# A change to a kernel

A Trainium2 kernel in raw Bass. Each change is traced through the code before it is run; then its result is given, and at the end why.

## The inputs

From the reference program:

~~~python
D_MODEL = 1024
BATCH = 1
SEQ = 1024
DEPTH = 1
DEC_BATCH = 1
DEC_SEQ = 64
PAST_LEN = 2048
CHUNK = 64
NH_A = 4
D_A = 1024
DH_A = D_A // NH_A
D_B = 1024
CONV_W = 31
D_FF = 2816
FFN_CONV_W = 3
EPS = 1e-6
SPLITS = [D_A, 2 * D_A, 3 * D_A, 4 * D_A, 4 * D_A + NH_A, 4 * D_A + 2 * NH_A, 4 * D_A + 2 * NH_A + 2 * D_B]
N_IN = 4 * D_A + 2 * NH_A + 2 * D_B + 2 * D_MODEL
kernel_name = 'mlstm_conformer_hybrid_stream'
_drawn_inputs = setup_inputs
def setup_inputs(seed: int = 0) -> dict:
    key = jax.random.key(seed)
    ks = jax.random.split(key, 32)
    nrm = jax.random.normal
    f32 = jnp.float32
    def gain(k, shape):
        return 1.0 + 0.05 * nrm(k, shape, f32)
    return {
        'x_prompt': nrm(ks[0], (BATCH, SEQ, D_MODEL), f32),
        'x_sample': nrm(ks[1], (DEC_BATCH, DEC_SEQ, D_MODEL), f32),
        'state_mlstm_C': 0.05 * nrm(ks[2], (DEPTH, DEC_BATCH, NH_A, DH_A, DH_A), f32),
        'state_mlstm_n': 0.1 * nrm(ks[3], (DEPTH, DEC_BATCH, NH_A, DH_A), f32),
        'state_mlstm_m': jax.random.uniform(ks[4], (DEPTH, DEC_BATCH, NH_A), f32, 0.0, 2.0),
        'cache_conv': 0.5 * nrm(ks[5], (DEPTH, DEC_BATCH, CONV_W - 1, D_B), f32),
        'cache_ffn_conv': nrm(ks[6], (DEPTH, DEC_BATCH, FFN_CONV_W - 1, 2 * D_FF), f32),
        'norm_mix_pre': gain(ks[7], (DEPTH, D_MODEL)),
        'norm_mix_post': gain(ks[8], (DEPTH, D_MODEL)),
        'norm_ffn_pre': gain(ks[9], (DEPTH, D_MODEL)),
        'norm_ffn_post': gain(ks[10], (DEPTH, D_MODEL)),
        'w_in': nrm(ks[11], (DEPTH, D_MODEL, N_IN), f32) * D_MODEL ** -0.5,
        'b_i': 0.1 * nrm(ks[12], (DEPTH, NH_A), f32),
        'b_f': jnp.linspace(3.0, 6.0, NH_A, dtype=f32)[None, :] + 0.1 * nrm(ks[13], (DEPTH, NH_A), f32),
        'mlstm_norm': gain(ks[14], (DEPTH, D_A)),
        'w_proj_a': nrm(ks[15], (DEPTH, D_A, D_MODEL), f32) * D_A ** -0.5,
        'conv_dw': nrm(ks[16], (DEPTH, CONV_W, D_B), f32) * CONV_W ** -0.5,
        'conv_b': 0.02 * nrm(ks[17], (DEPTH, D_B), f32),
        'conv_ln_g': gain(ks[18], (DEPTH, D_B)),
        'conv_ln_b': 0.02 * nrm(ks[19], (DEPTH, D_B), f32),
        'w_proj_b': nrm(ks[20], (DEPTH, D_B, D_MODEL), f32) * D_B ** -0.5,
        'b_proj_b': 0.02 * nrm(ks[21], (DEPTH, D_MODEL), f32),
        'b_merge': 0.1 * nrm(ks[22], (DEPTH, 2 * D_MODEL), f32),
        'w_out': nrm(ks[23], (DEPTH, D_MODEL, D_MODEL), f32) * D_MODEL ** -0.5,
        'w_up': nrm(ks[24], (DEPTH, D_MODEL, 2 * D_FF), f32) * D_MODEL ** -0.5,
        'ffn_dw': nrm(ks[25], (DEPTH, FFN_CONV_W, 2 * D_FF), f32) * FFN_CONV_W ** -0.5,
        'ffn_dw_b': 0.02 * nrm(ks[26], (DEPTH, 2 * D_FF), f32),
        'w_down': nrm(ks[27], (DEPTH, D_FF, D_MODEL), f32) * D_FF ** -0.5,
    }
def setup_inputs(seed=0):
    import zlib
    import numpy as np
    out = dict(_drawn_inputs(seed))
    spreads = {}
    factors = {'conv_ln_b': 4.615, 'ffn_dw_b': 3.501}
    for name, (base, spread) in spreads.items():
        noise = np.random.default_rng([zlib.crc32(name.encode()), seed]).standard_normal(out[name].shape)
        drawn = base * np.exp(spread * noise) if base else spread * noise
        out[name] = __import__('jax').numpy.asarray(drawn.astype(out[name].dtype))
    for name, factor in factors.items():
        out[name] = (out[name] * factor).astype(out[name].dtype)
    return out
~~~

## The kernel

This version passes the check below. Parts that the changes do not touch are left out, as marked.

~~~python
from contextlib import ExitStack
import concourse.bass as bass
from concourse import mybir
F32 = mybir.dt.float32
F32R = mybir.dt.float32r
ALU = mybir.AluOpType
ACT = mybir.ActivationFunctionType
P = 128
D = 1024
KB = D // P
SEQ, DEC = 1024, 64
S0 = SEQ
T = S0 + DEC
NC = 3
CH = 368
NH, DH = 4, 256
L = 128
NCHUNK = SEQ // L
NSTEP = NCHUNK + 1
# ... lines 20 to 34 left out
PV = {n: KB * j for j, n in enumerate(("pre", "post", "fpre", "fpost", "mnorm", "convb", "lng", "lnb",
# ... lines 36 to 42 left out
def cut(c, at=0):
# ... lines 44 to 58 left out
XN = 4
# ... lines 60 to 101 left out
while TAPS_SLOT[-1] < NOP * KB:
    TAPS_SLOT.append(min(TAPS_SLOT[-1] + (0 if len(TAPS_SLOT) in (7, 8, 9, 13) else 4 if len(TAPS_SLOT) < 14 else 3), NOP * KB))
# ... lines 104 to 106 left out
def in_slots():
    slots = []
    for r, at in enumerate(WSLOTS):
        slots.append(at)
        if r in SUM_AFTER:
            name, c = SUM_AFTER[r]
            slots.append(((name, 0), c))
# ... lines 114 to 120 left out
def xcut(c):
    return slice(c * XW, (c + 1) * XW)
# ... lines 123 to 130 left out
STEPS = [(h, j) for h in range(NH) for j in range(NSTEP)]
FULL = [s for s, (t, c) in enumerate(SLOTS) if t[0] not in ("mu", "var")]
NTH_FULL = {s: r for r, s in enumerate(FULL)}
STEP_AT = [S_B + 12 + i for i in range(len(STEPS))]
STEP_IN = {at: i for i, at in enumerate(STEP_AT)}
STEPS_END = FULL[STEP_AT[-1] + 3]
def step_at(s, after):
    if s not in NTH_FULL:
        return None
    return STEP_IN.get(NTH_FULL[s] - after)
def step_cols(j):
    return slice(j * L, (j + 1) * L) if j < NCHUNK else slice(T - L, T)
def conv_order(k):
# ... lines 144 to 150 left out
    first = ops[:max(ahead - 1, 0)]
    assert ahead - 1 <= CO
    left = ops[len(first):]
    mixed = []
    for i in range(CE):
        mixed += [("a", i), ("e", i)]
        while left and len(left) * CE > (CE - 1 - i) * (CO - len(first)):
            mixed.append(left.pop(0))
    return [("s", 0)] + first + mixed + [("c", 0), ("c", 1), ("c", 2)]
# ... lines 160 to 202 left out
def pcut(p, at=0):
    return slice(at + XP[p][0], at + XP[p][0] + XP[p][1])
# ... lines 205 to 210 left out
for j_, t_, p_ in PLAIN:
    plains += 2 if p_ == 3 else 1
    PLAIN_EVAC.append(plains)
# ... lines 214 to 232 left out
DH_W = FB // 2 * P
# ... lines 234 to 239 left out
def batch_of(b):
    return max(i for i, first in enumerate(G_BATCH) if first <= b)
# ... lines 242 to 246 left out
for s_, ((kind_, k_), c_) in enumerate(SLOTS):
    evacs += 4 if kind_ == "gate" else 2 if kind_ == "ua" and is_last(s_) else 1
    EVAC_AT.append(evacs)
def build(nc, x, wts, wdn, par, gate_par, c_in, conv_halo, ffn_halo, y_out, c_out, m_out,
# ... lines 251 to 257 left out
    scr_z = nc.dram_tensor("scr_z", (NH, T, DH), F32, kind="Internal").ap()
# ... lines 259 to 261 left out
    scr_neg = nc.dram_tensor("scr_neg", (NH, T), F32, kind="Internal").ap()
# ... lines 263 to 284 left out
    room = Room(at_w)
    fraw, flo, fhi = [], [], []
    for s in range(3):
        flo.append(Room(room.at)(f"flo{s}", [P, 1024], F32R))
        fraw.append(room(f"fraw{s}", [P, 1024]))
        fhi.append(room(f"fhi{s}", [P, 1024], F32R))
    room = Room(at_c)
# ... lines 292 to 298 left out
    mask = room("mask", [P, L])
    gt = room("gt", [P, NSTEP * 16])
    sm = [room(f"sm{s}", [P, 8]) for s in range(2)]
    room.at = max(room.at, at_dead + 8 * XP[0][1])
# ... lines 303 to 312 left out
    room = Room(at_rz + 8 * blk)
    n3, n3lo, n3hi = [], [], []
    for u in range(2):
        n3.append(Room(room.at)(f"n3w{u}", [P, 4, XP[2 * u][1]]))
        n3lo.append(room(f"n3lo{u}", [P, 4, XP[2 * u][1]], F32R))
        n3hi.append(room(f"n3hi{u}", [P, 4, XP[2 * u][1]], F32R))
    assert room.at <= at_rz + 12 * blk
    araw, alo, ahi = [], [], []
    for s in range(N_AS):
        room = Room(at_w + 4096 * ((s + 4) % 6) if s < 6 else at_s + 4096 * (s - 6))
        alo.append(Room(room.at)(f"alo{s}", [P, 512], F32R))
        araw.append(room(f"araw{s}", [P, 512]))
        ahi.append(room(f"ahi{s}", [P, 512], F32R))
# ... lines 326 to 331 stand in the diff
    r_f = room("r_f", [P, T])
    r_t = room("r_t", [P, T])
    row3 = room("row3", [P, T])
    g4 = room("g4", [P, T])
    room = Room(at_rz + 12 * blk)
# ... lines 337 to 340 left out
    assert room.at <= at_w
    room = Room(at_s)
    cb = [room(f"cb{s}", [P, 2, VW]) for s in range(2)]
# ... lines 344 to 352 stand in the diff
    csq = room("csq", [P, AW])
    early = (room.at - at_s) // blk
    assert early >= 5
# ... lines 356 to 367 left out
    room = Room(at_s + KB * blk)
# ... lines 369 to 374 left out
    room = Room(at_rx)
    xraw, xlo, xhi = [], [], []
    for m in range(N_WO, KB):
        xlo.append(Room(room.at)(f"xlo{m}", [P, 1024], F32R))
        xraw.append(room(f"xraw{m}", [P, 1024]))
        xhi.append(room(f"xhi{m}", [P, 1024], F32R))
# ... lines 381 to 386 left out
    for s in range(2):
        ulo.append(Room(at_rx + 16384 * s)(f"ulo{s}", [P, 2048], F32R))
        uraw.append(Room(at_rx + 16384 * s)(f"uraw{s}", [P, 2048]))
        uhi.append(Room(at_rx + 16384 * s + 8192)(f"uhi{s}", [P, 2048], F32R))
        slo.append(Room(at_w + 12288 * s)(f"slo{s}", [P, 1536], F32R))
        sraw.append(Room(at_w + 12288 * s)(f"sraw{s}", [P, 1536]))
        shi.append(Room(at_w + 12288 * s + 6144)(f"shi{s}", [P, 1536], F32R))
    room = Room(at_rx + 32768)
    ub0 = [room("ub00", [P, UBW])]
    ub1 = room("ub1", [P, UBW])
    ub0.append(room("ub01", [P, UBW]))
    cvb = room("cvb", [P, CVW])
    cva = room("cva", [P, CVW])
    t3hi.append(room("t3hi1", [P, 4, XP[2][1]], F32R))
    t3.append(Room(room.at)("t3w1", [P, 4, XP[2][1]]))
    t3lo.append(room("t3lo1", [P, 4, XP[2][1]], F32R))
# ... lines 403 to 407 left out
    for s in range(2):
        room = Room(at_rx + 16384 * s + 4 * FB * P)
        dsq.append(room(f"dsq{s}", [P, DW]))
        dss.append(room(f"dss{s}", [P, DW]))
        drt.append(room(f"drt{s}", [P, DW]))
        assert room.at <= at_rx + 16384 * (s + 1)
    room = Room(at_rx + 32768)
# ... lines 415 to 418 left out
    for at in (at_rz, at_rz + 8 * blk, at_s, at_s + 4 * blk, at_rz + 4 * blk, at_rz + 12 * blk):
        room = Room(at)
        for _ in range(5):
            n = len(graw)
            glo.append(Room(room.at)(f"glo{n}", [P, DW], F32R))
            graw.append(room(f"graw{n}", [P, DW]))
            ghi.append(room(f"ghi{n}", [P, DW], F32R))
        assert room.at <= at + 4 * blk
    with ExitStack() as ctx:
        ps = ctx.enter_context(nc.psum_tensor("ps", [P, 8 * 512], F32))
        def bank(b, a=0, n=512):
            return ps[:, b * 512 + a:b * 512 + a + n]
        def sem(name):
            return ctx.enter_context(nc.semaphore(name))
        par_in = sem("par_in")
        const_in = sem("const_in")
        const_set = sem("const_set")
        half_set = sem("half_set")
        x_in = [sem(f"x_in{i}") for i in range(4 + XN - 2)]
# ... lines 438 to 463 left out
        nb_in = [sem(f"nb_in{s}") for s in range(2)]
# ... lines 465 to 476 left out
        turned_set = sem("turned_set")
# ... lines 478 to 487 left out
        ssq = sem("ssq")
        rs_set = sem("rs_set")
        cupd = sem("cupd")
        zt_set = sem("zt_set")
        zs_set = sem("zs_set")
        z_out = [sem(f"z_out{s}") for s in range(2)]
# ... lines 494 to 551 left out
        g_out = [sem(f"g_out{s}") for s in range(2)]
        gh = sem("gh")
        gl = sem("gl")
        g_free = sem("g_free")
# ... lines 556 to 562 stand in the diff
            def weights(n):
                at = n if n < N_RING else n + KB - N_WO
                sp.dma_start(fraw[wslot(n)][:, :], wts[at]).then_inc(w_in[n % 3], 16)
            def load_x(c):
                for h in range(2):
                    rows = slice(KB + 4 * h, KB + 4 * h + 4)
                    sp.dma_start(fx[:, rows, xcut(c)], x[:, 4 * h:4 * h + 4, xcut(c)]).then_inc(x_in[2 * c + h if c < 2 else c + 2], 16)
# ... lines 570 to 581 left out
            def pair_weights(i, prod):
                kind, k = PAIRS_B[i]
                t, half = {1: (0, 0), 2: (0, 1), 7: (1, 0), 4: (1, 1)}[prod]
                sp.dma_start(araw[aslot(i, prod)][:, :], wts[W_B + 2 * i + t][:, 512 * half:512 * half + 512]).then_inc(a_in[i % 2], 16)
# ... lines 586 to 602 left out
            def store_v1(i):
# ... lines 604 to 607 left out
                else:
# ... lines 609 to 613 left out
                    to = scr_qkv[k, 2 * "kvq".index(kind) + 1]
                sp.dma_start(to, v1[:, :]).then_inc(v1_out, 16)
            def store_v0(i):
# ... lines 617 to 623 left out
                else:
# ... lines 625 to 629 left out
                    to = scr_qkv[k, 2 * "kvq".index(kind)]
# ... lines 631 to 643 left out
                    sp.wait_ge(qk_in, 32 + 64 * (h - 1))
                    sp.wait_ge(nq_full, NSTEP * (h - 1))
                for b in (0, 1, 4, 5):
                    sp.dma_start(qkv[h % 2][:, b, :], scr_qkv[h, b]).then_inc(qk_in, 16)
# ... lines 648 to 659 stand in the diff
                sp.wait_ge(zs_set, i + 1)
                sp.dma_start(scr_z[h, step_cols(j)][first:L], zs[i % 2][first:L, :]).then_inc(z_out[i % 2], 16)
            def pairs():
                for i, (kind, k) in enumerate(PAIRS_B):
                    was_v1 = i and PAIRS_B[i - 1][0] != "u"
                    nxt = i + 1 < NB
                    if nxt:
                        if i:
                            sp.wait_ge(grp_done, b_at(i - 1, 7, 1))
# ... lines 669 to 697 left out
                        if STORE_PAIR.get(j) == i - 1 and j + 2 < KB:
                            load_u(j + 2)
                    for j in range(KB):
                        if STORE_PAIR.get(j) == i:
# ... lines 702 to 720 stand in the diff
                        weights(tile + 3)
                    tile += 1
                if s == 3 * XN - 1:
                    sp.wait_ge(grp_done, done(s))
# ... lines 725 to 731 left out
                if s == GATE_END + 7:
                    sp.wait_ge(neg_set, 2)
                    sp.dma_start(scr_neg, r_f[0:NH, :]).then_inc(neg_out, 16)
                    sp.wait_ge(gate_dve, 14)
                    sp.dma_start(m_out, mouts[:, :]).then_inc(m_sto, 16)
                if s == GATE_END + 8:
# ... lines 738 to 744 stand in the diff
                    for h in range(NH):
                        sp.dma_start(decs[:, h, :], scr_dec[h].partition_broadcast(P)).then_inc(decs_in, 16)
                if s == S_B + 2:
                    store_v1(NB - 1)
# ... lines 749 to 766 left out
                    stored += 1
                if s == S_B:
                    pairs()
                i = step_at(s, 2)
# ... lines 771 to 777 stand in the diff
                if i is not None:
                    h, j = STEPS[i]
                    if j == NCHUNK:
                        sp.wait_ge(cupd, 2 * i + 2)
                        sp.dma_start(c_out[1][:, h], cb[1][:, :, :]).then_inc(cd_out, 16)
                i = step_at(s, 2)
# ... lines 784 to 787 left out
                if i is not None and STEPS[i][1] == NSTEP - 1 and STEPS[i][0] < 2:
                    load_head(STEPS[i][0] + 2)
                i = step_at(s, 1)
                if i is not None:
                    h, j = STEPS[i]
# ... lines 793 to 795 left out
                for j, at in PASS2_IN.items():
                    if s == FULL[S_B + at]:
# ... lines 798 to 804 left out
                            sp.wait_ge(gate_dve, 16)
                        elif C_HI[j] == 2:
                            sp.wait_ge(turned_set, len(STEPS))
                        else:
                            sp.wait_ge(nq_full if C_HI[j] in (4, 10) else s_full, NSTEP * (3 if C_HI[j] < 6 else 4))
                        sp.dma_start(fz[:, C_HI[j] + 1, :], scr_c[j]).then_inc(blk_in[j], 16)
                if s == FULL[STEP_AT[-1] + 4] + 1:
                    for j in range(2):
                        sp.wait_ge(z_out[j], 16 * len(STEPS) // 2)
                    sp.wait_ge(cp_out, 16 * NH)
                    sp.wait_ge(cd_out, 16 * NH)
                    sp.wait_ge(grp_done, done(s - 1))
                    sp.wait_ge(v1_out, 16 * V1_STORES[NB])
                    for m in range(early):
                        sp.dma_start(fa[:, m, :], scr_gb[m]).then_inc(gate_in[m], 16)
            sp.wait_ge(t_free, EVAC_AT[NS - 1])
# ... lines 821 to 828 left out
            for k in range(KB):
                h, b = divmod(k, 2)
                heads = scr_z[h].rearrange("(g q) (a n) -> a q g n", q=32, n=32)
# ... lines 832 to 850 left out
            for p in range(2):
                sp.dma_start(xc[p][:, :, 0:pw(p)], x[:, :, pcut(p)]).then_inc(x_in[p], 16)
# ... lines 853 to 855 left out
            def reload_x(p):
                sp.wait_ge(x1_out[p - 2], 16)
                sp.wait_ge(hn32, KB * (p - 1))
                sp.dma_start(xc[p % 2][:, :, 0:pw(p)], x[:, :, pcut(p)]).then_inc(x_in[p], 16)
# ... lines 860 to 876 left out
            def down_weights(n, h):
                cols = slice(h * DH_W, (h + 1) * DH_W)
                sp.dma_start(draw[n % 2][:, cols], wdn[n % KB][:, cols]).then_inc((a_in, w_in)[h][n % 2], 16)
# ... lines 880 to 909 left out
            def store_y(c):
                at, w = DCOL[c]
                for h, (b0, b1) in enumerate(Y_PARTS[c]):
                    sp.wait_ge(y_half, 2 * c + h + 1)
                    sp.dma_start(y_out[:, b0:b1, at:at + w], fd[c % 2][:, b0:b1, 0:w])\
                        .then_inc(y_sto[c % 2], 16)
            for n in range(3 * KB):
# ... lines 917 to 936 left out
                    sp.wait_ge(ft_set, 2 * FB)
                    sp.dma_start(ffn_tail, ftail[:, :]).then_inc(m_sto, 16)
                if c and m == 3:
# ... lines 940 to 946 stand in the diff
                sp.wait_ge(tail_out[j], 32 * KB // 2)
        @block.gpsimd
        def _(pool):
            pool.memset(ones[:, :], 1.0).then_inc(const_set, 1)
# ... lines 951 to 954 left out
            pool.memset(mask[:, :], 0.0).then_inc(const_set, 1)
# ... lines 956 to 961 left out
            pool.affine_select(out=mask[:, :], in_=mask[:, :], compare_op=ALU.is_ge, fill=-1e30,
                               base=0, pattern=[[1, L]], channel_multiplier=-1).then_inc(const_set, 1)
            def a_rest(i, prod):
                s = aslot(i, prod)
                t, half = {2: (0, 1), 4: (1, 1)}[prod]
                pool.wait_ge(w_hi, a_at(i, -prod))
                pool.dma_start(alo[s][:, :], wts[W_B + 2 * i + t][:, 512 * half:512 * half + 512], accum_op=ALU.add)\
# ... lines 969 to 989 left out
            for s in range(2):
                pool.memset(kvt[s][:, 2 * DH:DH + VW], 1.0).then_inc(const_set, 1)
            pool.wait_ge(const_set, 15)
            pool.memset(row3[0:NH, 0:SEQ:L], 0.0).then_inc(const_set, 1)
# ... lines 994 to 1000 left out
            for s in range(NS):
                i = step_at(s, 1)
                if i is not None:
                    p = i % 2
                    pool.wait_ge(dsm, 2 * i + 2)
                    pool.tensor_tensor(sm[p][:, 2:3], sm[p][:, 1:2], eps[:, 1:2], ALU.pow).then_inc(rs_set, 1)
# ... lines 1007 to 1026 left out
        def _(pe):
            def product(b, hi, lo, rows, src, cols, at=0, halfway=None, his=range(KB), los=range(KB, 2 * KB)):
                for k in range(KB):
                    w = slice(k * P, (k + 1) * P)
                    if rows is not None:
                        pe.wait_ge(*rows(k))
                    pe.matmul(b, hi[:, w], src[:, his[k], cols], start=(k == 0), stop=False)
                    pe.matmul(b, hi[:, w], src[:, los[k], cols], start=False, stop=False)
                    mm = pe.matmul(b, lo[:, w], src[:, his[k], cols], start=False, stop=(k == KB - 1))
                    if halfway is not None and k == at:
                        halfway()
                mm.then_inc(grp_done, 1)
            def first_product(b):
                hi, lo = fhi[0], flo[0]
                for h in range(2):
                    pe.wait_ge(x_hi, h + 1)
                    for k in range(4 * h, 4 * h + 4):
                        w = slice(k * P, (k + 1) * P)
                        pe.matmul(b, hi[:, w], rx[:, k, xcut(0)], start=(k == 0), stop=False)
                        pe.matmul(b, lo[:, w], rx[:, k, xcut(0)], start=False, stop=False)
                for h in range(2):
                    pe.wait_ge(x_lo, h + 1)
                    for k in range(4 * h, 4 * h + 4):
                        w = slice(k * P, (k + 1) * P)
# ... lines 1051 to 1069 left out
            def gate_turn():
# ... lines 1071 to 1076 left out
                for j in range(NSTEP):
                    mm = pe.transpose(bank(5, 0, 1536)[:, j * P:(j + 1) * P], g4[:, step_cols(j)], ident[:, :])
                mm.then_inc(g4_t, 1)
            def scores(i):
                h, j = STEPS[i]
                q = qkv[h % 2]
                cols = step_cols(j)
# ... lines 1084 to 1090 left out
                for b in range(2):
                    mm = pe.matmul(bank(3, 0, L), q[:, b, cols], q[:, 4 + b, cols], start=(b == 0), stop=(b == 1))
                mm.then_inc(s_full, 1)
            def values(i):
                h, j = STEPS[i]
                p = i % 2
                cols = step_cols(j)
                c = cb[j // NCHUNK]
                vt = kvt[p][:, DH:DH + VW]
# ... lines 1100 to 1104 left out
                if j == NCHUNK:
                    pe.wait_ge(cb_in, 16 * (h + 1))
                if j:
                    for b in range(2):
                        pe.matmul(bank(5, 0, VW), qkv[h % 2][:, 4 + b, cols], c[:, b, :], start=(b == 0), stop=(b == 1))
                pe.matmul(bank(4, 0, VW), wt[p][:, :], vt, start=True, stop=True).then_inc(nq_full, 1)
                for b in range(2):
                    mm = pe.matmul(bank(6 + b, 0, VW), kvt[p][:, b * P:(b + 1) * P], vt, start=True, stop=True)
# ... lines 1113 to 1132 left out
            def pairs():
                pe.wait_ge(x_log, XN)
                for i in range(NB):
                    for prod, u in order_b(i):
# ... lines 1137 to 1169 left out
                        for k in range(4):
                            c = slice(k * P, (k + 1) * P)
# ... lines 1172 to 1231 left out
            pe.wait_ge(a_set, len(STEPS))
            pe.wait_ge(hn_set, len(STEPS))
# ... lines 1234 to 1302 left out
            def part(prod, u):
                x = slice(XP[2 * u][0], XP[2 * u][0] + XP[2 * u][1])
                y = slice(XP[2 * u + 1][0], XP[2 * u + 1][0] + XP[2 * u + 1][1])
# ... lines 1306 to 1318 left out
            for j in range(N_PLAIN, FB):
                for prod, u in PAIR:
# ... lines 1321 to 1356 left out
                    for k in range(4):
                        c = slice((at + k) * P, (at + k + 1) * P)
# ... lines 1359 to 1374 left out
            def down(n, k, b):
                c, m = divmod(n, KB)
                w, g = DCOL[c][1], FB * c + k
                kk = slice(k * P, (k + 1) * P)
# ... lines 1379 to 1411 left out
        def _(act):
# ... lines 1413 to 1415 left out
            def minus(n):
                act.wait_ge(w_cast, 16 * NB + 16 * (n + 1 - N_BY_DVE))
                act.activation(flo[wslot(n)][:, :], fhi[wslot(n)][:, :].bitcast(F32), ACT.Copy, scale=-1.0).then_inc(w_hi, 1)
            act.preload_act_table_set("natural_log_exp_and_others")
            def x_squares(c, h):
                if c < 2:
                    act.wait_ge(x_in[2 * c + h], 16)
                else:
                    act.wait_ge(x_in[c + 2], 32)
                if c >= 2:
                    act.wait_ge(x_ms, c - 1)
                act.activation(xsq[c % 2][:, 4 * h:4 * h + 4, :], fx[:, KB + 4 * h:KB + 4 * h + 4, xcut(c)], ACT.Square)\
                    .then_inc(xsq_set, 1)
            def x_root(c):
                act.wait_ge(x_ms, c + 1)
                act.activation(rst[c][:, :], bank(2 + c, 0, XW), ACT.Ln, bias=eps[:, 0:1], scale=1.0 / D).then_inc(x_log, 1)
                act.wait_ge(x_log, c + 1)
                act.activation(rst[c][:, :], rst[c][:, :], ACT.Exp, scale=-0.5).then_inc(x_r, 1)
# ... lines 1434 to 1445 left out
            def scores(i):
                h, j = STEPS[i]
                p = i % 2
                act.wait_ge(w_neg, i + 1)
                act.activation(wt[p][:, :], wt[p][:, :], ACT.Exp).then_inc(w_exp, 1)
            def weighted_keys(i):
                h, j = STEPS[i]
# ... lines 1453 to 1455 left out
                act.wait_ge(turned_set, i + 1)
                act.activation(kvt[p][:, 0:DH], kvt[p][:, 0:DH], ACT.Copy, scale=gt[:, 16 * j + 12 + h:16 * j + 13 + h])\
                    .then_inc(kw_set, 1)
            def values(i):
                h, j = STEPS[i]
                p = i % 2
                if j:
                    act.wait_ge(nq_full, i + 1)
                    if i >= 2:
                        act.wait_ge(zt_set, i - 1)
                    act.activation(hn[p][:, :], bank(5, 0, VW), ACT.Copy, scale=gt[:, 16 * j + 4 + h:16 * j + 5 + h])\
                        .then_inc(t1_set, 1)
                act.wait_ge(hn_set, i + 1)
                if i:
                    act.wait_ge(ssq, i)
                act.activation(bank(2, 0, DH), hn[p][:, 0:DH], ACT.Square, accum_out=sm[p][:, 3:4]).then_inc(ssq, 1)
# ... lines 1472 to 1480 stand in the diff
                here = cols_of(s)
                if kind == "ua":
                    g = glub[k % 2]
                    n1 = min(here.stop, SEQ) - here.start
                    act.activation(g[:, HALO + here.start:HALO + here.start + n1], b[:, 0:n1], ACT.Copy, scale=0.5)\
                        .then_inc(t_free, 1)
                    if is_last(s):
                        act.activation(g[:, GS0:GW], b[:, n1:n1 + DEC], ACT.Copy, scale=0.5).then_inc(t_free, 1)
                elif kind == "ub":
                    if c == 0 and k:
                        act.wait_ge(glu_set, 2 * k)
                    if (kind, k) not in START:
                        act.activation(spl[0][:, here], b, ACT.Tanh, scale=0.5).then_inc(t_free, 1)
# ... lines 1494 to 1503 left out
                elif kind in ("q", "k", "v"):
                    h = k // 2
                    at = 2 * "kvq".index(kind) + k % 2
                    act.activation(qkv[h % 2][:, at, cut(c)], b, ACT.Copy, scale=DH ** -0.5 if kind == "k" else 1.0)\
                        .then_inc(t_free, 1)
                elif kind in ("ga", "gb", "o"):
# ... lines 1510 to 1519 left out
                    act.activation(spl[i % 2][:, cut(c)], b, ACT.Tanh, bias=bias, scale=0.5).then_inc(t_free, 1)
                    if kind == "gb" and c == NC - 1:
                        act.wait_ge(t_free, EVAC_AT[s])
                        act.activation(spl[i % 2][:, :], spl[i % 2][:, :], ACT.Copy, bias=0.5, scale=0.5).then_inc(spl_set, 1)
                    if kind == "o" and c == NC - 1:
                        act.wait_ge(t_free, EVAC_AT[s])
                        act.activation(spl[i % 2][:, :], spl[i % 2][:, :], ACT.Identity, bias=mnq[:, k:k + 1], scale=mnq[:, k:k + 1])\
                            .then_inc(spl_set, 1)
                elif kind == "mu":
                    act.activation(stat[:, cut(c)], b, ACT.Copy, scale=1.0 / P).then_inc(t_free, 1)
                else:
                    if c == 0:
                        act.wait_ge(xc_set, KB + 4)
                    act.activation(stat[:, cut(c)], b, ACT.Copy, scale=1.0 / D).then_inc(t_free, 1)
# ... lines 1534 to 1539 left out
            def a_minus(i, prod):
# ... lines 1541 to 1543 left out
                act.activation(alo[s][:, :], ahi[s][:, :].bitcast(F32), ACT.Copy, scale=-1.0).then_inc(w_hi, 1)
# ... lines 1545 to 1560 left out
            def first_of(i):
                kind, k = PAIRS_B[i]
                if kind == "g":
# ... lines 1564 to 1566 left out
                    act.activation(v0[i % 2][:, :], v0[i % 2][:, :], ACT.Tanh, bias=halfs[:, at:at + 1], scale=0.5).then_inc(spl_set, 1)
                elif kind == "k":
                    act.wait_ge(c11_set, 2 * i + 2)
                    act.wait_ge(c12_set, 2 * i + 2)
                    act.activation(v0[i % 2][:, :], v0[i % 2][:, :], ACT.Copy, scale=DH ** -0.5).then_inc(spl_set, 1)
            def second_of(i):
# ... lines 1573 to 1577 left out
                if kind == "k":
                    act.activation(v1[:, :], v1[:, :], ACT.Copy, scale=DH ** -0.5).then_inc(spl_set, 1)
# ... lines 1580 to 1582 left out
                act.activation(v1[:, :], v1[:, :], ACT.Tanh, bias=bias, scale=0.5).then_inc(spl_set, 1)
                act.wait_ge(spl_set, SPL_AT[i] + 1)
                act.activation(v1[:, :], v1[:, :], ACT.Copy, bias=0.5, scale=0.5).then_inc(spl_set, 1)
# ... lines 1586 to 1588 left out
            def conv_square(k):
# ... lines 1590 to 1593 left out
                act.activation(cacc[:, :], cacc[:, :], ACT.Square).then_inc(csq_sq, 1)
# ... lines 1595 to 1637 left out
            for s, ((kind, k), c) in enumerate(SLOTS):
# ... lines 1639 to 1650 left out
                i = step_at(s, 1)
                if i is not None:
                    weighted_keys(i)
                i = step_at(s, 0)
                if i is not None:
                    scores(i)
                if s == MEAN_AT:
                    act.wait_ge(csq_set, KB)
                    act.wait_ge(csum_set, 2)
                    act.activation(cacc[:, :], csum[:, :], ACT.Square, scale=KB ** -0.5).then_inc(csq_sq, 1)
                if s == DEV_AT:
                    act.wait_ge(xc_set, KB + 2)
                    act.activation(cacc[:, :], cacc[:, :], ACT.Square).then_inc(csq_sq, 1)
# ... lines 1664 to 1688 left out
                if (kind, k) == START[1] and is_last(s):
                    act.wait_ge(t_free, EVAC_AT[s])
                    act.activation(spl[0][:, :], spl[0][:, :], ACT.Tanh, scale=0.5).then_inc(spl_set, 1)
                if s == SLOT["gate", 0, NC - 1] + 2:
# ... lines 1693 to 1695 left out
                    act.activation(r_t[0:NH, :], r_t[0:NH, :], ACT.Exp, scale=-1.0).then_inc(gate_act, 1)
# ... lines 1697 to 1702 left out
                if s == GATE_END + 7:
                    act.activation(g4[64:64 + NH, :], row3[0:NH, :], ACT.Exp, scale=-1.0).then_inc(gate_act, 1)
# ... lines 1705 to 1709 left out
                if s == SLOT["var", 0, 2] + 1:
                    act.wait_ge(stat_set, 1)
                    act.activation(stat[:, :], stat[:, :], ACT.Exp, scale=-0.5).then_inc(stat_set, 1)
# ... lines 1713 to 1747 left out
            def root_of_sum(dst, b, n, w):
                act.wait_ge(o_ms, n)
                act.activation(dst[:, 0:w], bank(b, 0, w), ACT.Ln, bias=eps[:, 0:1], scale=1.0 / D).then_inc(o_log, 1)
                act.wait_ge(o_log, n)
                act.activation(dst[:, 0:w], dst[:, 0:w], ACT.Exp, scale=-0.5).then_inc(o_r, 1)
# ... lines 1753 to 1775 left out
            for i, (m, p) in enumerate(WO_ORDER):
# ... lines 1777 to 1779 left out
                act.activation(osq[i % 2][:, 0:pw(p)], bank(i % 6, 0, pw(p)), ACT.Square).then_inc(osq_set, 1)
                act.activation(fa[:, m, pcut(p)], bank(i % 6, 0, pw(p)), ACT.Copy,
                               scale=pars[:, PV["post"] + m:PV["post"] + m + 1]).then_inc(o_set, 1)
# ... lines 1783 to 1905 left out
            def down_hi(n, h):
                cols = slice(h * DH_W, (h + 1) * DH_W)
                act.wait_ge((a_in, w_in)[h][n % 2], W_DOWN[h][n % 2] + 16 * (n // 2 + 1))
                act.activation(dhi[n % 2][:, cols], draw[n % 2][:, cols], ACT.Copy).then_inc(w_hi, 1)
# ... lines 1910 to 1967 left out
            def last_r(c):
# ... lines 1969 to 1972 left out
                act.activation(drt[c % 2][:, 0:w], bank(6 + c % 2, 0, w), ACT.Ln, bias=eps[:, 0:1], scale=1.0 / D)\
                    .then_inc(o_log, 1)
                act.wait_ge(o_log, 8 + c + 1)
                act.activation(drt[c % 2][:, 0:w], drt[c % 2][:, 0:w], ACT.Exp, scale=-0.5).then_inc(o_r, 1)
            act.wait_ge(conv_done, 2 * FB)
            act.wait_ge(g_set, FB)
            for n in range(3 * KB):
# ... lines 1980 to 1994 left out
                if n == 2 * KB:
                    act.wait_ge(y_sto[0], 32)
                act.activation(dsq[n % 2][:, 0:w], bank(n % 6, 0, w), ACT.Square).then_inc(osq_set, 1)
                act.activation(fd[c % 2][:, m, 0:w], bank(n % 6, 0, w), ACT.Copy,
                               scale=pars[:, PV["fpost"] + m:PV["fpost"] + m + 1]).then_inc(o_set, 1)
# ... lines 2000 to 2008 left out
        def _(dve):
# ... lines 2010 to 2028 left out
            def x_rest(c):
                for h in range(2):
                    dve.wait_ge(x_hi, 2 * c + h + 1)
                    rows = slice(KB + 4 * h, KB + 4 * h + 4)
                    dve.tensor_tensor(rx[:, rows, xcut(c)], fn[:, 4 * h:4 * h + 4, xcut(c)],
                                      rx[:, 4 * h:4 * h + 4, xcut(c)].bitcast(F32), ALU.subtract).then_inc(x_lo, 1)
            dve.wait_ge(x_in[1], 16)
# ... lines 2036 to 2041 left out
            dve.tensor_scalar(mnq[:, :], pars[:, PV["mnorm"]:PV["mnorm"] + KB], 0.25 * DH ** 0.5, None, ALU.mult).then_inc(half_set, 1)
# ... lines 2043 to 2070 left out
            def gate_exponents():
# ... lines 2072 to 2074 left out
                ends = r_f[0:NH, L - 1:SEQ:L]
                dve.tensor_tensor(r_i[0:NH, 0:SEQ].rearrange("h (c l) -> h c l", l=L),
                                  g4[0:NH, 0:SEQ].rearrange("h (c l) -> h c l", l=L),
                                  ends.unsqueeze(2).broadcast_to([NH, NCHUNK, L]), ALU.subtract).then_inc(gate_dve, 1)
                dve.tensor_scalar(r_i[0:NH, S0:T], g4[0:NH, S0:T], r_f[0:NH, T - 1:T], None, ALU.subtract)\
                    .then_inc(gate_dve, 1)
                dve.tensor_scalar(r_t[0:NH, 0:L], r_f[0:NH, 0:L], -1.0, None, ALU.mult).then_inc(neg_set, 1)
                before = row3[0:NH, L - 1:SEQ - 1:L]
                dve.tensor_tensor(r_t[0:NH, L:SEQ].rearrange("h (c l) -> h c l", l=L),
                                  before.unsqueeze(2).broadcast_to([NH, NCHUNK - 1, L]),
                                  r_f[0:NH, L:SEQ].rearrange("h (c l) -> h c l", l=L), ALU.subtract).then_inc(gate_dve, 1)
# ... lines 2086 to 2092 left out
            def gate_columns():
                dve.wait_ge(g4_t, 1)
                cols9 = ps[:, 5 * 512:5 * 512 + NSTEP * P].rearrange("p (c t q) -> p c t q", t=4, q=32)
                dve.tensor_copy(gt[:, :].rearrange("p (c t h) -> p c t h", t=4, h=NH), cols9[:, :, :, 0:NH])\
                    .then_inc(gt_set, 1)
                dve.wait_ge(gt_set, 1)
                at = 16 * NCHUNK
                dve.memset(gt[0:L - DEC, at:at + NH], -1e30).then_inc(gt_set, 1)
                dve.memset(gt[0:L - DEC, at + 12:at + 16], 0.0).then_inc(gt_set, 1)
                floor = gt[:, :].rearrange("p (c t h) -> p c t h", t=4, h=NH)[:, :, 2, :]
                dve.tensor_scalar(floor, floor, 1e18, None, ALU.min).then_inc(gt_set, 1)
                dve.wait_ge(gt_set, 4)
                dve.tensor_tensor(floor, floor, floor, ALU.mult).then_inc(gt_set, 1)
            def turn(i):
# ... lines 2107 to 2128 stand in the diff
                dve.wait_ge(w_exp, i + 1)
                dve.wait_ge(s_full, i + 1)
                dve.tensor_tensor(wt[p][:, :], bank(3, 0, L), wt[p][:, :], ALU.mult).then_inc(a_set, 1)
            def values(i):
                h, j = STEPS[i]
                p = i % 2
                if j:
                    n1 = sum(1 for x in STEPS[:i + 1] if x[1])
                    dve.wait_ge(t1_set, n1)
                    dve.tensor_tensor(hn[p][:, :], bank(4, 0, VW), hn[p][:, :], ALU.add).then_inc(hn_set, 1)
                else:
                    dve.wait_ge(nq_full, i + 1)
                    if i >= 2:
                        dve.wait_ge(zt_set, i - 1)
                    dve.tensor_copy(hn[p][:, :], bank(4, 0, VW)).then_inc(hn_set, 1)
                dve.wait_ge(hn_set, i + 1)
                den = hn[p][:, DH:VW]
                at = 16 * j + 8 + h
                dve.scalar_tensor_tensor(sm[p][:, 0:1], den, den, gt[:, at:at + 1], ALU.mult, ALU.max).then_inc(dsm, 1)
                dve.wait_ge(dsm, 2 * i + 1)
                dve.wait_ge(ssq, i + 1)
                dve.scalar_tensor_tensor(sm[p][:, 1:2], sm[p][:, 0:1], DH * EPS, sm[p][:, 3:4], ALU.mult, ALU.add)\
                    .then_inc(dsm, 1)
                dve.wait_ge(n_full, i + 1)
                c = cb[j // NCHUNK]
# ... lines 2154 to 2251 left out
            def c_rest(j):
                if j is not None:
# ... lines 2254 to 2354 left out
            for s, ((kind, k), c) in enumerate(SLOTS):
# ... lines 2356 to 2377 left out
                if s == GATE_END + 7:
                    dve.wait_ge(gate_act, 6)
                    dve.tensor_copy(drow[:, 0:NCHUNK], g4[32:32 + NH, L - 1:SEQ:L]).then_inc(gate_dve, 1)
                    dve.tensor_copy(drow[:, NCHUNK:NSTEP], g4[32:32 + NH, T - 1:T]).then_inc(gate_dve, 1)
# ... lines 2382 to 2483 left out
            def residual(p):
                dve.wait_ge(o_r, 2 * p + 1)
                dve.wait_ge(x_in[p], 32)
# ... lines 2487 to 2635 left out
            def down_lo(n, h):
                cols = slice(h * DH_W, (h + 1) * DH_W)
# ... lines 2638 to 2732 left out
def kernel(**inputs):
# ... lines 2734 to 2746 left out
    at = 4 * D
# ... lines 2748 to 2769 left out
    def cols(a):
# ... lines 2771 to 2791 left out
    for name, a in (("x", xt), ("wts", wts), ("wdn", wdn), ("par", par), ("gate_par", gate_par), ("c_in", c_in),
                    ("conv_halo", conv_halo), ("ffn_halo", ffn_halo)):
        arrays[name] = np.ascontiguousarray(a)
        args.append(nc.dram_tensor(name, a.shape, F32, kind="ExternalInput").ap())
    for name, shape in (("y_out", (P, KB, T)), ("c_out", (2, P, NH, 2, VW)),
                        ("m_out", (NH, 2)), ("conv_tail", (2, P, KB, HALO)), ("ffn_tail", (P, 8 * FB))):
        args.append(nc.dram_tensor(name, shape, F32, kind="ExternalOutput").ap())
# ... lines 2799 to 2810 left out
~~~

## The check

Each version is built for the chip and then run in the instruction-level simulator with its race detector on. The run must end, and the outputs must be finite and agree with the reference within bounds. A version can fail by a data race, a semaphore race, a deadlock, NaN or inf, wrong values, a read of memory that it has not written, or a refusal by the build. The simulator fills memory that was never written with NaN and refuses most reads of bytes that still belong to an earlier tile.

## Change 1, to the kernel above

~~~diff
--- before.py
+++ after.py
@@ -326,6 +326,7 @@
     qkv = [Room(at_rz + s * 6 * blk)(f"qkv{s}", [P, 6, T]) for s in range(2)]
     room = Room(at_rz + 2 * blk)
     kvq = [room(f"kvq{s}", [P, 16, 32]) for s in range(2)]
+    nb = room("nb", [P, T])
     assert room.at <= at_rz + 4 * blk
     room = Room(at_rz + 6 * blk)
     r_i = room("r_i", [P, T])
@@ -344,9 +345,9 @@
     kvt = [room(f"kvt{s}", [P, DH + VW]) for s in range(2)]
     wt = [room(f"wt{s}", [P, L]) for s in range(2)]
     hn = [room(f"hn{s}", [P, VW]) for s in range(2)]
-    zt = [room(f"zt{s}", [P, DH]) for s in range(2)]
+    zt = room("zt", [P, DH])
     zs = [room(f"zs{s}", [P, DH]) for s in range(2)]
-    nb = [room(f"nb{s}", [P, L]) for s in range(2)]
+    kvq.append(room("kvq2", [P, 16, 32]))
     rst = [Room(room.at + 4 * XW * c)(f"rst{c}", [P, XW]) for c in range(XN)]
     f_d = room("f_d", [P, AH + 1])
     c16 = room("c16", [P, AW], mybir.dt.bfloat16)
@@ -556,7 +557,7 @@
         xz_in = sem("xz_in")
         y_half = sem("y_half")
         y_sto = [sem(f"y_sto{s}") for s in range(2)]
-        kvq_in = [x_in[4], x_in[5]]
+        kvq_in, KVQ_BASE = [x_in[4], x_in[5], y_sto[0]], (32, 32, 0)
         block = ctx.enter_context(nc.Block())
         @block.sync
         def _(sp):
@@ -648,12 +649,12 @@
             def load_squares(i):
                 h, j = STEPS[i]
                 at = step_cols(j).start
-                if i >= 2:
-                    sp.wait_ge(turned_set, i - 1)
+                if i >= 3:
+                    sp.wait_ge(turned_set, i - 2)
                 for b in range(4):
-                    sp.dma_start(kvq[i % 2][32 * b:32 * b + 32, :, :],
+                    sp.dma_start(kvq[i % 3][32 * b:32 * b + 32, :, :],
                                  scr_qkv[h, 0:4, :, at + 32 * b:at + 32 * b + 32].rearrange("k (a q) n -> q (k a) n", q=32))\
-                        .then_inc(kvq_in[i % 2], 16)
+                        .then_inc(kvq_in[i % 3], 16)
             def store_head(i):
                 h, j = STEPS[i]
                 first = 0 if j < NCHUNK else L - DEC
@@ -702,19 +703,19 @@
                             store_conv(j)
                 sp.wait_ge(grp_done, ring_free(N_A + 2))
                 weights(N_A + 2)
-            def load_nb(i):
-                h, j = STEPS[i]
-                sp.dma_start(nb[i % 2][:, :], scr_neg[h][step_cols(j)].partition_broadcast(P)).then_inc(nb_in[i % 2], 16)
+            def load_nb(h, half):
+                cols = slice(0, 4 * L) if half == 0 else slice(4 * L, T)
+                sp.dma_start(nb[:, cols], scr_neg[h][cols].partition_broadcast(P)).then_inc(nb_in[half], 16)
             tile = 0
             stored = 0
             for s, ((kind, k), c) in enumerate(SLOTS):
-                i = step_at(s, -1)
+                i = step_at(s, -2)
                 if i is not None:
                     load_squares(i)
                 i = step_at(s, 1)
-                if i is not None and i + 2 < len(STEPS):
+                if i is not None and STEPS[i][1] in (3, NCHUNK) and STEPS[i][0] + 1 < NH:
                     sp.wait_ge(w_neg, i + 1)
-                    load_nb(i + 2)
+                    load_nb(STEPS[i][0] + 1, STEPS[i][1] // NCHUNK)
                 if is_last(s) and kind not in ("mu", "var"):
                     if tile + 3 < N_A or tile + 3 >= N_IN:
                         sp.wait_ge(grp_done, done(s))
@@ -738,7 +739,7 @@
                     sp.wait_ge(neg_out, 16)
                     sp.wait_ge(gate_dve, 16)
                     sp.dma_start(scr_dec, drow[:, :]).then_inc(neg_out, 16)
-                    load_nb(0), load_nb(1)
+                    load_nb(0, 0), load_nb(0, 1)
                     sp.dma_start(cb[1][:, :, :], c_in[:, 0]).then_inc(cb_in, 16)
                 if s == GATE_END + 9:
                     sp.wait_ge(neg_out, 32)
@@ -771,7 +772,7 @@
                 if i is not None and STEPS[i][1] == NCHUNK - 1:
                     sp.wait_ge(cupd, 2 * i + 2)
                     sp.dma_start(c_out[0][:, STEPS[i][0]], cb[0][:, :, :]).then_inc(cp_out, 16)
-                i = step_at(s, 4)
+                i = step_at(s, 3)
                 if i is not None:
                     store_head(i)
                 i = step_at(s, 4)
@@ -940,7 +941,7 @@
                     store_y(c - 1)
                     load_xz(c)
             store_y(2)
-            sp.wait_ge(y_sto[0], 80)
+            sp.wait_ge(y_sto[0], 64 * len(STEPS) // 3 + 80)
             sp.wait_ge(y_sto[1], 32)
             sp.wait_ge(m_sto, 32)
             for j in range(2):
@@ -1472,9 +1473,9 @@
             def normed(i):
                 p = i % 2
                 act.wait_ge(rs_set, i + 1)
-                if i >= 2:
-                    act.wait_ge(zs_set, i - 1)
-                act.activation(zt[p][:, :], hn[p][:, 0:DH], ACT.Copy, scale=sm[p][:, 2:3]).then_inc(zt_set, 1)
+                if i:
+                    act.wait_ge(zs_set, i)
+                act.activation(zt[:, :], hn[p][:, 0:DH], ACT.Copy, scale=sm[p][:, 2:3]).then_inc(zt_set, 1)
             def evac(s, kind, k, c):
                 b = bank(s % 2, 0, width(s))
                 act.wait_ge(grp_done, done(s))
@@ -2107,22 +2108,23 @@
                 p = i % 2
                 if i >= 2:
                     dve.wait_ge(n_full, i - 1)
-                dve.wait_ge(kvq_in[p], 32 + 64 * (i // 2 + 1))
-                dve.transpose(kvt[p][:, 0:2 * DH], kvq[p][:, :, :].rearrange("p a n -> p (a n)")).then_inc(turned_set, 1)
+                dve.wait_ge(kvq_in[i % 3], KVQ_BASE[i % 3] + 64 * (i // 3 + 1))
+                dve.transpose(kvt[p][:, 0:2 * DH], kvq[i % 3][:, :, :].rearrange("p a n -> p (a n)")).then_inc(turned_set, 1)
             def rows_out(i):
                 p = i % 2
                 if i >= 2:
                     dve.wait_ge(z_out[p], 16 * (i // 2))
                 dve.wait_ge(zt_set, i + 1)
-                dve.transpose(zs[p][:, :], zt[p][:, :]).then_inc(zs_set, 1)
+                dve.transpose(zs[p][:, :], zt[:, :]).then_inc(zs_set, 1)
             def exponents(i):
                 h, j = STEPS[i]
                 p = i % 2
-                dve.wait_ge(nb_in[p], 16 * (i // 2 + 1))
+                if j in (0, 4):
+                    dve.wait_ge(nb_in[j // 4], 16 * (h + 1))
                 if i >= 2:
                     dve.wait_ge(nq_full, i - 1)
                 at = 16 * j + h
-                dve.scalar_tensor_tensor(wt[p][:, :], nb[p][:, :], gt[:, at:at + 1], mask[:, :], ALU.add, ALU.min)\
+                dve.scalar_tensor_tensor(wt[p][:, :], nb[:, step_cols(j)], gt[:, at:at + 1], mask[:, :], ALU.add, ALU.min)\
                     .then_inc(w_neg, 1)
             def scores(i):
                 p = i % 2
~~~

### Trace

1. Hunks in order.
- `nb` becomes one [P, T] buffer after `kvq0` and `kvq1` at `at_rz + 2 * blk`.
- `zt` becomes a single [P, DH]; the two old `nb` buffers leave `at_s`; `kvq2` is added there.
- `kvq_in` gains `y_sto[0]`, with bases (32, 32, 0).
- `load_squares` rotates over three slots and waits `turned_set` at i - 2.
- `load_nb` loads a head's half row, cols 0:512 or 512:1088, on `nb_in[half]`.
- The main sync loop issues squares at `-2`, and nb loads at j = 3 and j = 8.
- The first nb loads are head 0's two halves.
- `store_head` moves from 4 to 3.
- The final wait on `y_sto[0]` becomes `64 * len(STEPS) // 3 + 80`.
- `normed` writes the one `zt` after `zs_set` at i.
- `turn`, `rows_out` and `exponents` follow the new buffers.

2. Space. `kvq0` and `kvq1` take 16*32*4 = 2048 B each, and `nb` takes 1088*4 = 4352 B, in total 8448 B. If `blk` is one T row of fp32 (4352 B), two blocks are 8704 B and the assert holds with 256 B left; the definition of `blk` is not printed. In `at_s`, 1024 B of `zt` and 2*512 B of `nb` leave, and 2048 B of `kvq2` arrive. The net is zero, so `rst` and all rooms after it keep their addresses. The list `kvq` exists before `kvq.append`.

3. Does `nb` overlap live data? It lies in blocks 2 and 3 of `qkv[0]`. `load_head` writes blocks 0, 1, 4, 5, and `scores` and `values` on the tensor engine read only b and 4 + b, so the attention steps leave it alone. The printed evacuation of kind "v" can write `qkv[0]` blocks 2 and 3, but whether such slots come after `GATE_END + 8` depends on the unprinted slot list. At the end, a pass-2 load writes `fz[:, 3]` after `turned_set` reaches 36. Whether `turn(35)` follows `exponents(35)` on the vector queue is in omitted lines. Neither point can be settled here.

4. Rotation of squares. Steps are 4*9 = 36.
- i = 0, 1, 2 load slots 0, 1, 2 with no wait.
- i = 3 reuses slot 0 after `turned_set` >= 1, which is the end of `turn(0)`.
- i = 17 uses slot 2 after `turned_set` >= 15, the end of `turn(14)`, the slot's previous reader.
- i = 35 uses slot 2 after 33, the end of `turn(32)`.
Counts: `turn(0)` waits 32 + 64 = 96 on `x_in[4]`. `turn(2)` waits 64 on `y_sto[0]`, `turn(17)` waits 384, and `turn(35)` waits 64*12 = 768. Each load gives four DMAs of 16, and the next load on the same semaphore comes only after the turn that waited. No partial count can stand in for another, provided `y_sto[0]` is 0 at the start, and its printed increments elsewhere come only from `store_y`, much later.

5. `nb` halves. For h = 0, j = 0 waits `nb_in[0]` >= 16 and j = 4 waits `nb_in[1]` >= 16. At j = 3, `w_neg` >= 4 says steps 0 to 3 have read cols 0:512, so head 1's first half may land. At j = 8, `w_neg` >= 9 covers j = 4 to 8, whose columns are 512:1024 and 960:1088. Head 1 then waits 32 on each. Head 3 waits 64, and its loads come from `h + 1 < NH` at head 2. `8 // NCHUNK` is 1 and `3 // NCHUNK` is 0, so the semaphore index fits. The operand `nb[:, step_cols(j)]` is [128, 128] fp32 in SBUF, as before in shape.

6. Single `zt`. `normed(1)` waits `zs_set` >= 1, the end of `rows_out(0)`, which is the reader of `zt`. `rows_out(1)` waits `zt_set` >= 2. `normed(35)` waits 35. Could this close a cycle? `rows_out(i - 1)` needs `zt_set` at i, supplied by the previous `normed`, and `z_out` from stores two steps back. Neither needs `normed(i)`. The exact vector slot of `rows_out` is not printed, so only the printed dependencies are shown acyclic.

7. `store_head` one slot earlier waits `zs_set` at i + 1. At that s, `load_squares(i + 5)` precedes it on the sync queue and needs `turned_set` >= i + 3. Those turns depend on squares already issued. No cycle shows in the printed lines.

8. Other waits on `y_sto[0]`. After attention it stands at 12 * 64 = 768. `store_y` still adds to it: `.then_inc(y_sto[c % 2], 16)` for c = 0 and c = 2. The old final 80 is five stores, and the new final wait 768 + 80 = 848 matches. The scalar engine, however, has
`if n == 2 * KB: act.wait_ge(y_sto[0], 32)`.
No hunk touches it. Formerly 32 meant that both parts of `store_y(0)` had finished reading `fd[0]`.

9. What does that wait now guard? At n = 16, c = 2 and m = 0. The semaphore has been at 768 or more since `turn(35)`, so `>= 32` is already met. The scalar engine goes on to `act.activation(fd[c % 2][:, m, 0:w], ...)`, a write to `fd[0][:, 0]`. `store_y(0)` reads `fd[0][:, b0:b1, 0:w]`, beginning with the first blocks.

10. Could something else order them? `y_half` only shows that the values are ready before the DMA starts. `dsq`, `osq_set` and the banks concern different memory. The Trainium skill's page "DMA: Bandwidth & Descriptors" says that only the full completion increment shows a transfer done; issue on the sync queue does not. The only completion signal of the c = 0 store is `y_sto[0]`, and the next printed wait on it is sync's at the end. The omitted lines before this wait, 1980 to 1994, might hold another, but the explicit wait at n = 16 exists exactly for this hazard and is now void. The store of c = 0 and the write of c = 2 are unordered.

11. Does it hang or alter arithmetic? The final wait 848 is reachable, since 768 + 32 + 48 = 848. Values may even come out right if the store finishes in time, because blocks of c = 1 lie between. The detector needs only the missing order.

12. Weighing. The slot rotation, the nb halves and the single `zt` close on printed waits. The placement of `nb` in block 3 stays partly unseen, and a fault there would most likely be a race as well. The certain fault is the stale threshold 32 on a semaphore that starts the last phase at 768. The forecast is a data race on `fd[0]` between the output store of column part 0 and the scalar engine's write for part 2.

Verdict before the run: it fails with a data race (chance of passing: 5 in 100).

### Result

The version passed the check. It also gave the right result on a Trainium2 chip.

## Why change 1 passed

A near version failed with a data race:

~~~text
PsumBankConflict: PSUM bank conflict (core 0): Activation WRITE(ps) and the earlier DVE READ(ps) both use PSUM bank 2, partitions 0-31, and nothing orders them: the earlier instruction is DVE instruction #1177 and engine Activation is only synchronized with DVE instructions through #1174.
Prior Instruction I-22869 : DVE StreamTranspose wait:S[zt_set]>=34 out=[dt.float32@zs0_142_set:[[256, 128], [1, 256]]] in=[dt.float32@ps_set+1280:[[4096, 128], [1, 256]]]  update:S[zs_set]++1
[cut]
~~~

From that version to this one (the hunks that bear on the fault; 4 others are left out):

~~~diff
--- before.py
+++ after.py
@@ -346,5 +346,6 @@
     wt = [room(f"wt{s}", [P, L]) for s in range(2)]
     hn = [room(f"hn{s}", [P, VW]) for s in range(2)]
-    zs = [room(f"zs{s}", [P, DH]) for s in range(3)]
+    zt = room("zt", [P, DH])
+    zs = [room(f"zs{s}", [P, DH]) for s in range(2)]
     kvq.append(room("kvq2", [P, 16, 32]))
     rst = [Room(room.at + 4 * XW * c)(f"rst{c}", [P, XW]) for c in range(XN)]
@@ -429,6 +430,4 @@
         def bank(b, a=0, n=512):
             return ps[:, b * 512 + a:b * 512 + a + n]
-        def zt(i):
-            return bank(2, i % 2 * DH, DH)
         def sem(name):
             return ctx.enter_context(nc.semaphore(name))
@@ -1470,12 +1468,13 @@
                         .then_inc(t1_set, 1)
                 act.wait_ge(hn_set, i + 1)
-                if i >= 2:
-                    act.wait_ge(zs_set, i - 1)
-                act.activation(zt(i), hn[p][:, 0:DH], ACT.Square, accum_out=sm[p][:, 3:4]).then_inc(ssq, 1)
+                if i:
+                    act.wait_ge(ssq, i)
+                act.activation(bank(2, 0, DH), hn[p][:, 0:DH], ACT.Square, accum_out=sm[p][:, 3:4]).then_inc(ssq, 1)
             def normed(i):
                 p = i % 2
                 act.wait_ge(rs_set, i + 1)
-                act.wait_ge(ssq, i + 1)
-                act.activation(zt(i), hn[p][:, 0:DH], ACT.Copy, scale=sm[p][:, 2:3]).then_inc(zt_set, 1)
+                if i:
+                    act.wait_ge(zs_set, i)
+                act.activation(zt[:, :], hn[p][:, 0:DH], ACT.Copy, scale=sm[p][:, 2:3]).then_inc(zt_set, 1)
             def evac(s, kind, k, c):
                 b = bank(s % 2, 0, width(s))
@@ -2113,8 +2112,9 @@
                 dve.transpose(kvt[p][:, 0:2 * DH], kvq[i % 3][:, :, :].rearrange("p a n -> p (a n)")).then_inc(turned_set, 1)
             def rows_out(i):
-                if i >= 3:
-                    dve.wait_ge(z_out[i % 3], 16 * (i // 3))
+                p = i % 2
+                if i >= 2:
+                    dve.wait_ge(z_out[p], 16 * (i // 2))
                 dve.wait_ge(zt_set, i + 1)
-                dve.transpose(zs[i % 3][:, :], zt(i)).then_inc(zs_set, 1)
+                dve.transpose(zs[p][:, :], zt[:, :]).then_inc(zs_set, 1)
             def exponents(i):
                 h, j = STEPS[i]
~~~

The change leaves one `zt` for all steps, so `normed(i)` could overwrite rows that `rows_out(i - 1)` still reads. `if i: act.wait_ge(zs_set, i)` keeps it right: step 34 waits for 34, the end of `rows_out(33)`, while `rows_out` waits `zt_set` at i + 1.

The near version put `zt(i)` in halves of PSUM bank 2. Its message shows a DVE transpose with `zt_set` >= 34, so `rows_out(33)`, reading at element 1280 = 2*512 + 256. The other party is likely the Copy of `normed(34)`, which waited only `rs_set` and `ssq` >= 35; the last `zs_set` wait before it, at the Square of step 34, was >= 33, through `rows_out(32)`. It wrote the other half, but the PSUM page's rule, and the message, go by bank and quadrant. Here `zt` is in SBUF, and the printed DVE work of these steps never touches bank 2.

The other weak place is `act.wait_ge(y_sto[0], 32)`, already met at 768. The hazard is a write after the store's read. The DMA page says that when a later descriptor on one engine's queue completes, an earlier one has finished reading. `down_weights` loads on the same sync queue, waited for in `down_hi`, likely give that order. The lookahead is not printed, and whether the checker uses this rule or credits increments already landed is not shown.

The trace in hindsight. Step 10 was right that issue on the sync queue alone shows nothing done, but it went wrong in concluding "The store of c = 0 and the write of c = 2 are unordered". It took the DMA page's rule about completed writes and applied it to a store whose SBUF side is only read. The same page says a later completion on one engine's queue does guarantee that the earlier descriptor has finished reading. Store and weight loads both span 128 partitions, so each uses all 16 engines, and `act.wait_ge((a_in, w_in)[h][n % 2], ...)` waits for full counts of such loads, some of them likely issued after the store. That path should have been followed before the race was called certain.

Steps 9 and 12 were right that the threshold 32 no longer shows the store complete; "certain" did not follow. Step 11's "The detector needs only the missing order" assumed how the detector credits a wait that is already met. The counts 768 and 848, the slot rotation and step 6's `zt` order are correct.

To carry over. When a semaphore is reused and an old threshold becomes void, check whether the hazard is against the DMA's read or its write, and follow later waited DMAs on the same queue before calling a race. When a buffer moves from SBUF into PSUM, check order between engines by bank and quadrant, not by columns.
